# A change to a kernel

A Trainium2 kernel in raw Bass. Each change is traced through the code before it is run; then its result is given, and at the end why.

## The inputs

From the reference program:

~~~python
D_MODEL = 1024
BATCH = 1
SEQ = 512
DEPTH = 2
RET_HEADS = 4
RET_QK_DIM = D_MODEL // RET_HEADS
RET_V_DIM = 2 * RET_QK_DIM
RET_QK_W = RET_HEADS * RET_QK_DIM
RET_V_W = RET_HEADS * RET_V_DIM
RET_CHUNK = 128
ROPE_BASE = 10000.0
SB_HEADS = 16
SB_DIM = 64
SB_W = SB_HEADS * SB_DIM
SB_BLOCK = 128
D_FF = 4 * D_MODEL
N_MOD = 6
EPS = 1e-6
GN_EPS = 1e-5
IN_SPLITS = (RET_QK_W, RET_QK_W, RET_V_W, RET_V_W, SB_W, SB_W, SB_W, D_MODEL, D_MODEL)
IN_W = sum(IN_SPLITS)
kernel_name = "hybrid_retention_stickbreaking_gated_block"
_drawn_inputs = setup_inputs
def setup_inputs(seed: int = 0) -> dict:
    key = jax.random.key(seed)
    ks = jax.random.split(key, 16)
    f32 = jnp.float32
    def w(k, shape, fan_in):
        return jax.random.normal(k, shape, f32) * (fan_in ** -0.5)
    def gain(k, shape):
        return 1.0 + 0.02 * jax.random.normal(k, shape, f32)
    return {
        "x": jax.random.normal(ks[0], (BATCH, SEQ, D_MODEL), f32),
        "c": jax.random.normal(ks[1], (BATCH, D_MODEL), f32),
        "norm_mix_g": gain(ks[2], (DEPTH, D_MODEL)),
        "w_in": w(ks[3], (DEPTH, D_MODEL, IN_W), D_MODEL),
        "w_ret_out": w(ks[4], (DEPTH, RET_V_W, D_MODEL), RET_V_W),
        "w_sb_out": w(ks[5], (DEPTH, SB_W, D_MODEL), SB_W),
        "w_mix_out": w(ks[6], (DEPTH, D_MODEL, D_MODEL), D_MODEL),
        "norm_mlp_g": gain(ks[7], (DEPTH, D_MODEL)),
        "w_up": w(ks[8], (DEPTH, D_MODEL, D_FF), D_MODEL),
        "w_down": w(ks[9], (DEPTH, D_FF, D_MODEL), D_FF),
        "w_ada": w(ks[10], (DEPTH, D_MODEL, N_MOD * D_MODEL), D_MODEL),
        "b_ada": 0.02 * jax.random.normal(ks[11], (DEPTH, N_MOD * D_MODEL), f32),
        "final_g": gain(ks[12], (D_MODEL,)),
    }
def setup_inputs(seed=0):
    import zlib
    import numpy as np
    out = dict(_drawn_inputs(seed))
    spreads = {}
    factors = {'norm_mix_g': 3.283, 'norm_mlp_g': 2.876, 'final_g': 2.878}
    for name, (base, spread) in spreads.items():
        noise = np.random.default_rng([zlib.crc32(name.encode()), seed]).standard_normal(out[name].shape)
        drawn = base * np.exp(spread * noise) if base else spread * noise
        out[name] = __import__('jax').numpy.asarray(drawn.astype(out[name].dtype))
    for name, factor in factors.items():
        out[name] = (out[name] * factor).astype(out[name].dtype)
    return out
~~~

## The kernel

This version passes the check below. Parts that the changes do not touch are left out, as marked.

~~~python
import math
from contextlib import ExitStack
import numpy as np
import concourse.bass as bass
from concourse import mybir
P = 128
D = 1024
SEQ = 512
DEPTH = 2
KT = D // P
TB = SEQ // P
UNIT = 256
IN_W = 11264
RET_HEADS, RET_QK, RET_V = 4, 256, 512
SB_HEADS, SB_DIM = 16, 64
SB_GROUPS = SB_HEADS * SB_DIM // UNIT
D_FF = 4096
QUARTERS = D_FF // D
MODS = 6
SHIFT1, SCALE1, GATE1, SHIFT2, SCALE2, GATE2 = range(MODS)
EPS, GN_EPS = 1e-6, 1e-5
RQ, RK, RV, RG = 0, 1024, 2048, 4096
# ... lines 23 to 27 left out
SB_LAST = SB_LOOP + 4 * (SB_GROUPS - 1)
GB_LAST = SB_LAST + 4
SB_OUT = GB_LAST + 1
MIX = SB_OUT + 4
MLP = MIX + 4
LAYER_UNITS = MLP + 8 * QUARTERS
# ... lines 34 to 40 stand in the diff
ADA_BATCH = 4
ADA_LOOP = 3 * ADA_BATCH
assert ADA_LOOP * RET_LOOPS == ADA_UNITS and ADA_FIRST == 2 * ADA_BATCH
ADA_CREDIT = 2
def has_ada(layer, i, batch):
    return layer < DEPTH - 1 or i < RET_LOOPS - 1 or batch == 0
ADA_STEPS = ADA_UNITS + ADA_CREDIT
LO_CREDIT = 4
OFF = [0, 512, 1024, 896]
WID = [SEQ - P * j for j in range(TB)]
CAUSAL = sum(WID)
V_AT, P_AT = 2048, 6144
HALF = SEQ // 2
HALVES = (slice(0, HALF), slice(HALF, SEQ))
NORM_STEPS = 2 * KT
BIG = 3.0e38
class Chain:
    def __init__(self, eng, sem):
        self.eng, self.sem, self.base, self.count = eng, sem, 0, 0
    def mark(self, ins):
        ins.then_inc(self.sem, 1)
        self.count += 1
    def settle(self):
        self.eng.wait_ge(self.sem, self.base + self.count)
    def link(self, ins):
        self.mark(ins)
        self.settle()
def hybrid_trunk(nc, x, c, norm_mix_g, w_in, w_ret_out, w_sb_out, w_mix_out, norm_mlp_g,
# ... lines 69 to 74 left out
    with ctx:
        def sb(name, shape, dt=f32):
            return ctx.enter_context(nc.sbuf_tensor(name, shape, dt))
        def sem(name):
            return ctx.enter_context(nc.semaphore(name))
        x_T = sb("x_T", [P, KT, SEQ])
        h_hi = sb("h_hi", [P, KT, SEQ], f32r)
        h_lo = sb("h_lo", [P, KT, SEQ], f32r)
# ... lines 83 to 85 left out
        first_y = nc.alloc_sbuf_tensor_at("first_y", [P, 2, KT, SEQ], f32, offset=y_base)
        ya = sb("ya", [P, KT, SEQ])
# ... lines 88 to 90 left out
        slab = sb("slab", [P, 4 * CAUSAL])
# ... lines 92 to 101 left out
        ones = sb("ones", [P, P])
        upto = sb("upto", [P, P])
        before = sb("before", [P, P + 1])
        mod = sb("mod", [P, (DEPTH * MODS + 2) * KT])
        vecs = sb("vecs", [P, 6, KT])
        c_act = sb("c_act", [P, KT])
        ones_lane = sb("ones_lane", [P, LANE])
        lane_c = sb("lane_c", [P, 1])
        n_scale = sb("n_scale", [P, 2 * DEPTH * KT])
        n_shift = sb("n_shift", [P, 2 * DEPTH * KT])
        eps_c = sb("eps_c", [P, 1])
        gn_eps_c = sb("gn_eps_c", [P, 1])
        def part(at, *shape):
            n = math.prod(shape)
            assert at + n <= WORK
            v = work[:, at:at + n]
            if len(shape) == 2:
                v = v.rearrange("p (a b) -> p a b", a=shape[0])
            if len(shape) == 3:
                v = v.rearrange("p (a b c) -> p a b c", a=shape[0], b=shape[1])
            return v
        row_sum = part(4096, 2, SEQ)
        c_lane = part(5120, KT, LANE)
# ... lines 125 to 132 stand in the diff
        v_lo = y_lo[:, 4:8, :]
        g_ret = part(4096, TB, SEQ)
        p_ret = part(P_AT, CAUSAL)
        p_hi = y_hi[:, 4:8, :].rearrange("p a b -> p (a b)")[:, 0:CAUSAL]
        rope_t = part(8192, 2, SEQ)
        rot = part(7680, SEQ)
# ... lines 139 to 144 left out
        ada_rows = sb("ada_rows", [P, UNIT])
        v_next, v_sb = (part(at, TB, UNIT) for at in (0, 5120))
        terms = part(6144, 2, CAUSAL)
        causal_t, carry_t = slab[:, 0:CAUSAL], slab[:, CAUSAL:2 * CAUSAL]
        logits = slab[:, 2 * CAUSAL:4 * CAUSAL].rearrange("p (a n) -> p a n", a=2)
        gate_t = part(8704, SEQ)
        sg = part(0, KT, SEQ)
        merged_t = part(4096, 2, SEQ)
        relu_t = part(0, 2, SEQ)
        u_t = part(1024, 2, SEQ)
        y_T = part(2048, KT, SEQ)
        proj = ctx.enter_context(nc.psum_tensor("proj", [P, 2, SEQ], f32))
        att = ctx.enter_context(nc.psum_tensor("att", [P, 6, SEQ], f32))
# ... lines 158 to 161 left out
        def rstd_of(t):
            return att[:, t, 0:HALF]
        def scaled(g):
            return att[:, 2 + g % 2, 0:HALF]
        def tail_late(j):
            return att[:, TAIL_BANKS[j], 0:HALF]
        def turned_out(t, half):
            return att[:, (2, 0)[t - 1] + half, :] if t in (1, 2) else proj[:, half, :]
        FINAL_BANKS = (1, 4)
        def final_ms(t):
            return att[:, FINAL_BANKS[t], 0:2]
# ... lines 173 to 178 left out
        ADA_COLS = slice(UNIT, 2 * UNIT)
        def row_at(i):
            return OFF[TB - 1 - i]
        def row_wid(i):
            return P * (i + 1)
        def scores_of(a):
# ... lines 185 to 191 stand in the diff
        rows_done, rows_copied = sem("rows_done"), sem("rows_copied")
        first_turned, first_taken = sem("first_turned"), sem("first_taken")
# ... lines 194 to 199 stand in the diff
        proj_done = sem("proj_done")
        bank_free = [sem("bank_free0"), sem("bank_free1")]
        squared, sq_used, ms_done, rstd_ready = sem("squared"), sem("sq_used"), sem("ms_done"), sem("rstd_ready")
        x_normed, h_half, h_ready = sem("x_normed"), sem("h_half"), sem("h_ready")
        tail_done, tail_added = sem("tail_done"), sem("tail_added")
        qk_rotated, qk_half, qk_ready = sem("qk_rotated"), sem("qk_half"), sem("qk_ready")
        scores_done, probs_ready, ret_done = sem("scores_done"), sem("probs_ready"), sem("ret_done")
        v_half, probs_made, probs_half = sem("v_half"), sem("probs_made"), sem("probs_half")
        moments_ready, ret_rstd_ready, ret_normed = (
            sem("moments_ready"), sem("ret_rstd_ready"), sem("ret_normed"))
        ret_turned, ret_gated, sig_ready = sem("ret_turned"), sem("ret_gated"), sem("sig_ready")
        z_done, log_ready, logits_ready = sem("z_done"), sem("log_ready"), sem("logits_ready")
        weights_exp, weights_turned, weights_ready = sem("weights_exp"), sem("weights_turned"), sem("weights_ready")
        sb_done, sb_half, sb_ready = sem("sb_done"), sem("sb_half"), sem("sb_ready")
        k_half, q_half, v_now = sem("k_half"), sem("q_half"), sem("v_now")
        gate_used, merged_sum, merged_half, merged_ready = (
            sem("gate_used"), sem("merged_sum"), sem("merged_half"), sem("merged_ready"))
        u_ready, u_half, u_split = sem("u_ready"), sem("u_half"), sem("u_split")
        y_turned, y_stored, y_stored_dve = (
            sem("y_turned"), sem("y_stored"), sem("y_stored_dve"))
        dve_own, act_own = sem("dve_own"), sem("act_own")
        def tiles(w):
            return w.rearrange("l (k p) n -> p l k n", p=P)
        win_v, wret_v, wsb_v, wmix_v, wup_v, wdown_v, wada_v = map(
# ... lines 224 to 226 left out
        def _(sp):
            bias_rows = b_ada.rearrange("l (n p) -> (l n) p", p=P)
            sp.dma_start(rows[0:bias_rows.shape[0], :], bias_rows).then_inc(rows_in, 16)
            sp.dma_start(x_tok, x.rearrange("b (t p) d -> p (b t) d", p=P)).then_inc(x_in, 16)
            def load_ada(layer, i, k):
                if k < ADA_BATCH:
                    src = wada_v[:, ds(layer, 1), :, ds((ADA_FIRST + k) * UNIT + i * (ADA_LOOP * UNIT), UNIT)]
                else:
                    src = wada_v[:, ds((layer + i) % DEPTH, 1), :, ds((i + 1) % RET_LOOPS * (ADA_LOOP * UNIT) + (k - ADA_BATCH) * UNIT, UNIT)]
                sp.wait_ge(ada_summed, ADA_STEPS * layer + ADA_LOOP * i + k - 1 + ADA_CREDIT)
                sp.dma_start(ada_raw[:, k % 2:k % 2 + 1, :, :], src).then_inc(ada_in[k % 2], 16)
            def load(pair, unit, src):
# ... lines 239 to 250 stand in the diff
                l1 = ds(layer, 1)
                first = layer * LAYER_PAIRS
                def w_in_cols(col):
                    return win_v[:, l1, :, ds(col, UNIT)]
                for i in range(RET_LOOPS):
                    pair = first + RET_PAIRS * i
                    for j in range(2):
                        head_qk, head_v = (2 * i + j) * RET_QK, (2 * i + j) * RET_V
                        cols = [RQ + head_qk, RK + head_qk, RV + head_v, RV + UNIT + head_v,
                                RG + head_v, RG + UNIT + head_v]
                        for n, col in enumerate(cols):
                            if layer or i or j or n >= 2:
                                load(pair, 6 * j + n, w_in_cols(col))
                            for k in ([], [], [], [0, 1], [2], [3])[n] if has_ada(layer, i, j) else []:
                                load_ada(layer, i, ADA_BATCH * j + k)
                    for m in range(4):
                        load(pair, 12 + m, wret_v[:, l1, ds(KT * i, KT), m * UNIT:(m + 1) * UNIT])
                        for k in ([], [8, 9], [10], [11])[m] if has_ada(layer, i, 2) else []:
                            load_ada(layer, i, k)
                for n, col in enumerate([SK, SV, SQ]):
                    load(first, SB_FIRST + n, win_v[:, l1, :, col:col + UNIT])
                for g in range(SB_GROUPS - 1):
                    pair = first + 2 * g
                    for n, col in enumerate([GA - UNIT, SK, SV, SQ]):
# ... lines 275 to 287 left out
            for t in range(TB - 1):
                sp.wait_ge(y_stored_dve, t + 1)
                sp.wait_ge(y_stored, t + 1)
                sp.dma_start(out[0, t * P:(t + 1) * P, :], x_tok[:, t, :]).then_inc(out_stored, 16)
            sp.wait_ge(out_stored, 16 * TB)
        @block.gpsimd
        def _(pool):
            pool.memset(ident[:, :], 0.0).then_inc(consts_made, 1)
            pool.memset(ones[:, :], 1.0 / D).then_inc(consts_made, 1)
# ... lines 297 to 302 left out
            pool.affine_select(out=upto[:, :], in_=upto[:, :], compare_op=ALU.is_gt, fill=0.0,
                               base=0, pattern=[[1, P]], channel_multiplier=-1).then_inc(consts_made, 1)
            pool.affine_select(out=before[:, :], in_=before[:, :], compare_op=ALU.is_gt, fill=0.0,
                               base=0, pattern=[[-1, P + 1]], channel_multiplier=1).then_inc(consts_made, 1)
            pool.memset(lane_c[:, :], 0.0).then_inc(consts_made, 1)
            pool.wait_ge(consts_made, 9)
# ... lines 309 to 314 stand in the diff
                    for part_of in range(4):
                        ks = slice(2 * part_of, 2 * part_of + 2)
                        ins = pool.tensor_tensor(w_lo[:, s, ks, :], w_raw[:, s // 2, ks, P * (s % 2):P * (s % 2 + 1)],
                                                 w_hi[:, s, ks, :], ALU.subtract)
                    ins.then_inc(lo_ready, 1)
        @block.scalar
        def _(act):
            own = Chain(act, act_own)
# ... lines 323 to 327 left out
            act.activation(c_act[:, :], vecs[:, 0, :], ACT.Sigmoid).then_inc(c_sig, 1)
            act.preload_act_table_set(EXP_LN)
            def square(n, k, buffers):
                if k >= 2:
                    act.wait_ge(sq_used, 8 * n + max(2, k - 1))
                act.activation(buffers[0][:, k % 2, :], x_T[:, k, :], ACT.Square).then_inc(squared, 1 if k < 6 else 2)
            def square_half(n, k, t, buffers):
                act.wait_ge(sq_used, 8 * n + k - 1)
                act.activation(buffers[0][:, k % 2, HALVES[t]], x_T[:, k, HALVES[t]], ACT.Square).then_inc(squared, 1)
            for k in range(KT):
                if k % 2:
                    act.wait_ge(x_turned, k + 1)
                    act.activation(x_T[:, k, :], att[:, k % 6, :], ACT.Copy).then_inc(x_ready, 1)
# ... lines 341 to 344 left out
            def split_weights(pair, unit, j, part_of=None):
                s = unit % 2
                if part_of != 1:
                    act.wait_ge(raw_in[s], 16 * (pair + unit // 2 + 1))
                ks = slice(0, KT) if part_of is None else slice(KT // 2 * part_of, KT // 2 * (part_of + 1))
                ins = act.activation(w_hi[:, 2 * s + j, ks, :], w_raw[:, s, ks, P * j:P * (j + 1)], ACT.Copy)
                if part_of != 0:
                    ins.then_inc(hi_ready, 1)
# ... lines 353 to 355 left out
                act.wait_ge(bank_free[half], 2 * pair + unit + 2)
            def root(n, t):
                rstd = rstd_of(t)
                act.wait_ge(ms_done, 2 * n + t + 1)
                own.link(act.activation(rstd, rstd, ACT.Ln, bias=eps_c[:, :]))
# ... lines 361 to 367 stand in the diff
                act.activation(ret_rstd[:, 2 * t:2 * t + 2], final_ms(t), ACT.Exp, scale=-0.5).then_inc(rstd_ready, 1)
                act.wait_ge(rstd_ready, 4 * DEPTH + t + 1)
            def store_second(t, turned):
                act.wait_ge(y_turned, turned)
                act.activation(x_tok[:, t, SEQ:2 * SEQ], turned_out(t, 1), ACT.Copy,
                               scale=final_rstd(t)).then_inc(y_stored, 1)
# ... lines 374 to 383 left out
                final_root(1)
                store_second(2, 7)
                store_second(3, 8)
            def first_root():
                act.wait_ge(ms_done, 2)
# ... lines 389 to 398 stand in the diff
                    act.wait_ge(mods_ready, n)
                act.wait_ge(x_normed, NORM_STEPS * n + g + 1)
                act.activation(h_hi[:, k, HALVES[t]], scaled(g), ACT.Identity,
                               bias=n_shift[:, ds(KT * n + k, 1)]).then_inc(h_half, 1)
            def tail_first(n, pair, unit, buffers):
# ... lines 404 to 412 left out
            def norm_tail(n, pair, unit, buffers):
                tail_first(n, pair, unit, buffers)
                for g in range(NORM_STEPS):
# ... lines 416 to 422 left out
                    if 6 <= g < 10:
                        split_weights(pair, unit + 2, (g - 6) // 2, g % 2)
            def copy_ada(layer, i, batch):
                act.wait_ge(ada_added, 6 * layer + 3 * i + batch + 1)
                act.activation(ada_rows[:, :], att[:, ADA_BANK, 0:UNIT], ACT.Copy).then_inc(ada_copied, 1)
            def sigmoid(dst, src):
                ins = act.activation(dst, src, ACT.Sigmoid)
                act.preload_act_table_set(EXP_LN)
                return ins
            for layer in range(DEPTH):
# ... lines 433 to 449 stand in the diff
                        head = 4 * layer + 2 * i + j
                        u = 6 * j
                        for unit in (u, u + 1):
                            for half in range(2):
                                products(pair, unit, half)
# ... lines 455 to 459 left out
                                split_weights(pair, unit + 2, half)
                        for n in range(2):
                            act.wait_ge(qk_rotated, 2 * head + n + 1)
                            act.activation(qk_hi[:, 2 * n:2 * n + 2, :], qk[:, 2 * n:2 * n + 2, :],
                                           ACT.Copy).then_inc(qk_half, 1)
                        for unit in (u + 2, u + 3):
                            for half in range(2):
                                products(pair, unit, half)
                                col = UNIT * (unit - u - 2)
                                act.activation(v_hi[:, 2 * half:2 * half + 2, col:col + UNIT],
                                               proj[:, half, :].rearrange("p (a n) -> p a n", a=2),
                                               ACT.Copy).then_inc(v_half, 1)
                            for half in range(2):
                                split_weights(pair, unit + 2, half)
                        for n, j in enumerate((0, 1, 3, 2)):
                            act.wait_ge(probs_made, 4 * head + n + 1)
                            act.activation(p_hi[:, OFF[j]:OFF[j] + WID[j]], p_ret[:, OFF[j]:OFF[j] + WID[j]],
                                           ACT.Copy).then_inc(probs_half, 1)
                        for n in range(4):
                            if n == 2:
                                act.preload_act_table_set(EXP_LN)
                                act.wait_ge(moments_ready, head + 1)
                                own.link(act.activation(ret_rstd[:, :], moments[:, :, 1], ACT.Ln, bias=gn_eps_c[:, :],
                                                        scale=1.0 / RET_V))
                                act.activation(ret_rstd[:, :], ret_rstd[:, :], ACT.Exp,
                                               scale=-0.5).then_inc(ret_rstd_ready, 1)
# ... lines 486 to 496 left out
                def store_k(pair, unit, half):
                    products(pair, unit, half)
                    act.activation(k_hi[:, half, :], proj[:, half, :], ACT.Copy).then_inc(k_half, 1)
                def store_q(pair, unit, half):
                    products(pair, unit, half)
                    act.activation(q_hi[:, half, :], proj[:, half, :], ACT.Copy,
                                   scale=SB_DIM ** -0.5).then_inc(q_half, 1)
                    split_weights(pair, unit + 2, half)
                def store_v(pair, unit, half, to=v_next):
                    products(pair, unit, half)
                    act.activation(to[:, 2 * half:2 * half + 2, :],
                                   proj[:, half, :].rearrange("p (a n) -> p a n", a=2),
                                   ACT.Copy).then_inc(bank_free[half], 1)
# ... lines 510 to 513 left out
                def logs(n):
                    for a in range(2):
# ... lines 516 to 518 left out
                        act.activation(terms[:, a, :], terms[:, a, :], ACT.Ln, bias=1.0).then_inc(log_ready, 1)
# ... lines 520 to 522 left out
                def head_pair_out(n, tile):
                    act.wait_ge(sb_done, n + 1)
                    act.activation(y_hi[:, tile, :], att[:, SB_OUT_BANK:SB_OUT_BANK + 1, :], ACT.Copy).then_inc(sb_half, 1)
# ... lines 526 to 590 left out
                for m in range(4):
                    for half in range(2):
                        act.wait_ge(merged_sum, KT * layer + 2 * m + half + 1)
                        act.activation(h_hi[:, 2 * m + half, :], merged_t[:, half, :], ACT.Copy).then_inc(merged_half, 1)
# ... lines 595 to 604 left out
                def up(pair, f):
                    for m in range(4):
                        for half in range(2):
# ... lines 608 to 611 left out
                            act.activation(y_hi[:, k, :], u_t[:, half, :], ACT.Copy).then_inc(u_half, 1)
# ... lines 613 to 635 left out
        def _(pe):
# ... lines 637 to 640 left out
            pe.transpose(att[:, 0, 0:n_rows], rows[0:n_rows, :], ident[0:n_rows, 0:n_rows])
            pe.transpose(att[:, 0, n_rows:n_rows + 6 * KT], decay_t[0:6 * KT, 0:P],
                         ident[0:6 * KT, 0:6 * KT]).then_inc(vecs_turned, 1)
            pe.wait_ge(x_in, 16)
            for k in range(KT):
                if k == 0:
                    pe.wait_ge(vecs_ready, 1)
                if k >= 6:
                    pe.wait_ge(x_ready_dve if k % 2 == 0 else x_ready, 1)
                for t in range(TB):
# ... lines 651 to 670 stand in the diff
                pe.wait_ge(squared, 10)
                pe.matmul(att[:, 0, :], ones[:, :], at_layer[0][:, 1, :], start=False, stop=True).then_inc(ms_done, 2)
            def first_products(ks):
                for j in range(2):
                    if ks[0] == 0:
                        pe.wait_ge(lo_ready, j + 1 + LO_CREDIT)
                        pe.wait_ge(bank_free[j], 1)
                    for k in ks:
                        if j == 0:
                            pe.wait_ge(h_ready, 2 * (k + 1))
                        for m, (w, a) in enumerate(((w_hi, h_hi), (w_hi, h_lo), (w_lo, h_hi))):
                            last = pe.matmul(proj[:, j, :], w[:, j, k, :], a[:, k, :],
                                             start=k == 0 and m == 0, stop=k == KT - 1 and m == 2)
                    if ks[-1] == KT - 1:
                        last.then_inc(proj_done, 1)
# ... lines 686 to 706 stand in the diff
                    last = pe.matmul(att[LANE * q:LANE * (q + 1), ADA_BANK, 0:UNIT], ones_lane[:, :], ada_sum[:, q, :],
                                     start=True, stop=True)
                last.then_inc(ada_added, 1)
            def turn_ada(layer, i, batch):
                pe.wait_ge(ada_copied, 6 * layer + 3 * i + batch + 1)
                for j in range(2):
                    last = pe.transpose(att[:, ADA_BANK, UNIT + P * j:UNIT + P * (j + 1)],
                                        ada_rows[:, P * j:P * (j + 1)], ident[:, :])
                last.then_inc(ada_turned, 1)
            def unit_turning_ada(layer, i, pair, unit):
                half_unit(pair, unit, 0, h_hi, h_lo)
                add_ada(layer, i, 2)
                half_unit(pair, unit, 1, h_hi, h_lo)
# ... lines 720 to 767 left out
            def mean_square(n, t, buffers):
# ... lines 769 to 771 left out
                pe.matmul(rstd_of(t), ones[:, :], buffers[0][:, 1, HALVES[t]], start=False, stop=True).then_inc(ms_done, 1)
# ... lines 773 to 786 left out
            def turn_first_tokens(pair, unit):
                pe.wait_ge(x_normed, NORM_STEPS * 2 * DEPTH + KT)
# ... lines 789 to 815 left out
            def normed_unit(n, pair, unit, buffers):
                for t in range(2):
                    k0 = 0
                    for step in (1, 1, 1, 1, 1, 1, 1, 1) if t == 0 else (1, 1, 1, 1, 4):
                        for j in range(2):
# ... lines 821 to 824 left out
                            for k in range(k0, k0 + step):
                                if j == 0:
                                    pe.wait_ge(h_ready, NORM_STEPS * n + KT * t + k + 1)
# ... lines 828 to 835 left out
            for layer in range(DEPTH):
# ... lines 837 to 914 left out
                def outputs(n, tile):
                    pe.wait_ge(weights_ready, 2 * n + 2)
                    for j in range(TB):
                        for a in range(2):
                            col = 2 * SB_DIM * tile + SB_DIM * a
# ... lines 920 to 976 left out
            for k in range(KT):
                if k == KT - 1:
                    final_mean_square(1, at_layer)
                for t in (2, 3):
                    if t == 3 and k % 4 == 0:
                        pe.wait_ge(*((y_stored_dve, 1) if k == 0 else (y_stored, 1)))
                    if k >= 6:
                        pe.wait_ge(x_normed, NORM_STEPS * n + k + 3)
# ... lines 985 to 988 left out
        def _(dve):
            own = Chain(dve, dve_own)
# ... lines 991 to 1004 left out
            dve.tensor_tensor(c_act[:, :], c_act[:, :], vecs[:, 0, :], ALU.mult).then_inc(c_ready, 1)
            def add_square(n, k, buffers):
                if 1 <= k <= KT - 2:
# ... lines 1008 to 1011 left out
                    dve.tensor_tensor(sq_sum, sq[:, 0, :] if k == 1 else sq_sum, sq[:, k % 2, :],
                                      ALU.add).then_inc(sq_used, 2 if k in (1, 6) else 1)
            def add_last_square(n, t, buffers):
# ... lines 1015 to 1017 left out
                dve.tensor_tensor(sq_sum, sq_sum, buffers[0][:, 0, HALVES[t]], ALU.add).then_inc(sq_used, 1)
            def copy_x(k):
                dve.wait_ge(x_turned, k + 1)
                dve.tensor_copy(x_T[:, k, :], att[:, k % 6, :]).then_inc(x_ready_dve, 1)
            def weigh_rows(acc, raw, done):
                own.link(dve.tensor_scalar(acc, raw[:, 0, :], c_act[:, 0:1], None, ALU.mult))
                for k in range(1, KT):
                    ins = dve.scalar_tensor_tensor(acc, raw[:, k, :], c_act[:, k:k + 1], acc, ALU.mult, ALU.add)
                    if k < KT - 1:
                        own.link(ins)
                    else:
                        ins.then_inc(done, 1)
            dve.wait_ge(c_ready, 1)
            dve.tensor_copy(c_lane, c_act[:, :].rearrange("p (k n) -> p k n", n=1).to_broadcast([P, KT, LANE])
                            ).then_inc(c_spread, 1)
            for k in range(KT):
                if k % 2 == 0:
                    copy_x(k)
# ... lines 1036 to 1046 stand in the diff
                    dve.wait_ge(rstd_ready, 2)
                if k >= 2:
                    dve.wait_ge(h_ready, 2 * (k - 1))
                dve.scalar_tensor_tensor(att[:, 2 + k % 2, :], x_T[:, k, :], n_scale[:, k:k + 1], att[:, 0, :],
                                         ALU.mult, ALU.mult).then_inc(x_normed, 2)
            def first_low(k):
# ... lines 1053 to 1067 stand in the diff
                gain = vecs[:, 1 + DEPTH * which:1 + DEPTH * (which + 1), :].rearrange("p a b -> p (a b)")
                own.mark(dve.scalar_tensor_tensor(n_scale[:, ds(KT * n, KT)], mod[:, ds(shift + KT, KT)], 1.0,
                                                  gain[:, ds(layer * KT, KT)], ALU.add, ALU.mult))
                dve.tensor_copy(n_shift[:, ds(KT * n, KT)], mod[:, ds(shift, KT)]).then_inc(mods_ready, 1)
            def sum_ada(layer, i, k):
                dve.wait_ge(ada_in[k % 2], 16 * (ADA_UNITS // 2 * layer + ADA_LOOP // 2 * i + k // 2 + 1))
                weigh_rows(ada_sum[:, k % ADA_BATCH, :], ada_raw[:, k % 2, :, :], ada_summed)
            def take_ada(layer, i, batch):
                dve.wait_ge(ada_turned, 6 * layer + 3 * i + batch + 1)
                at = MODS * KT * layer + 2 * (ADA_FIRST + ADA_BATCH * batch)
                at = ds(at + i * (2 * ADA_LOOP) if batch == 0 else at + i * (MODS * KT - 2 * ADA_LOOP), 2 * ADA_BATCH)
                cols = mod[:, at].rearrange("p (q j) -> p q j", j=2)
                turned = att[:, ADA_BANK, ADA_COLS].rearrange("p (j q l) -> p q j l", j=2, l=LANE)[:, :, :, 0]
                ins = dve.tensor_tensor(cols, cols, turned, ALU.add)
                ins.then_inc(ada_taken, 1)
# ... lines 1083 to 1087 left out
            def free(ins, half):
                ins.then_inc(bank_free[half], 1)
# ... lines 1090 to 1093 left out
            def add_tail(n, j, t, pair, unit, gate_col):
# ... lines 1095 to 1098 left out
                else:
                    products(pair, unit, j)
                    dve.scalar_tensor_tensor(x, tail_late(j), gate, x, ALU.mult, ALU.add).then_inc(tail_added, 1)
            def scale_step(n, g):
# ... lines 1103 to 1105 left out
                if g >= 2:
                    dve.wait_ge(h_ready, NORM_STEPS * n + g - 1)
                dve.scalar_tensor_tensor(scaled(g), x_T[:, k, HALVES[t]], n_scale[:, ds(KT * n + k, 1)],
                                         rstd_of(t), ALU.mult, ALU.mult).then_inc(x_normed, 1)
            def low_step(n, g):
                k, t = g % KT, g // KT
                dve.wait_ge(h_half, NORM_STEPS * n + g + 1)
                dve.scalar_tensor_tensor(h_lo[:, k, HALVES[t]], scaled(g), n_shift[:, ds(KT * n + k, 1)],
                                         h_hi[:, k, HALVES[t]], ALU.add, ALU.subtract).then_inc(h_ready, 1)
# ... lines 1115 to 1132 left out
            def apply_gain(k, cols):
                dve.tensor_scalar(y_T[:, k, cols], x_T[:, k, cols], vecs[:, 5, k:k + 1], None,
                                  ALU.mult).then_inc(x_normed, 1)
            def store_first(t, turned):
                dve.wait_ge(y_turned, turned)
                dve.tensor_scalar(x_tok[:, t, 0:SEQ], turned_out(t, 0), final_rstd(t), None,
                                  ALU.mult).then_inc(y_stored_dve, 1)
# ... lines 1140 to 1161 left out
            for layer in range(DEPTH):
                first = layer * LAYER_PAIRS
                dve.sem_inc(ada_summed, ADA_CREDIT)
                for i in range(RET_LOOPS):
                    pair = first + RET_PAIRS * i
                    for h in range(2):
                        head = 4 * layer + 2 * i + h
                        u = 6 * h
                        def low_v(n):
                            half, col = n % 2, UNIT * (n // 2)
# ... lines 1172 to 1176 left out
                        for n in range(2):
# ... lines 1178 to 1186 left out
                            dve.tensor_tensor(b, b, rot, ALU.add).then_inc(qk_rotated, 1)
# ... lines 1188 to 1190 left out
                        for n in range(2):
                            dve.wait_ge(qk_half, 2 * head + n + 1)
                            dve.tensor_tensor(qk_lo[:, 2 * n:2 * n + 2, :], qk[:, 2 * n:2 * n + 2, :],
                                              qk_hi[:, 2 * n:2 * n + 2, :], ALU.subtract).then_inc(qk_ready, 1)
# ... lines 1195 to 1200 left out
                        for j in (0, 1, 3, 2):
                            dve.tensor_tensor(p_ret[:, OFF[j]:OFF[j] + WID[j]], att_flat[:, OFF[j]:OFF[j] + WID[j]],
                                              decay_t[:, 0:WID[j]], ALU.mult).then_inc(probs_made, 1)
                        for n, j in enumerate((0, 1, 3, 2)):
                            dve.wait_ge(probs_half, 4 * head + n + 1)
                            ins = dve.tensor_tensor(p_lo[:, OFF[j]:OFF[j] + WID[j]], p_ret[:, OFF[j]:OFF[j] + WID[j]],
                                                    p_hi[:, OFF[j]:OFF[j] + WID[j]], ALU.subtract)
                        ins.then_inc(probs_ready, 1)
# ... lines 1209 to 1229 left out
                        dve.tensor_tensor(moments[:, :, 1], moments[:, :, 1], mean_diff[:, :],
                                          ALU.add).then_inc(moments_ready, 1)
                        dve.wait_ge(ret_rstd_ready, head + 1)
                        for t in range(TB):
                            dve.tensor_scalar(qk[:, t, :], att[:, RET_BANKS[t], :], moments[:, t, 0:1],
                                              ret_rstd[:, t:t + 1], ALU.subtract, ALU.mult).then_inc(ret_normed, 1)
                        silu(2)
                        taken(pair, u + 5, 0)
                        for e in range(4):
# ... lines 1239 to 1244 left out
                            dve.tensor_tensor(y_lo[:, 4 * h + e, :], gated_t, y_hi[:, 4 * h + e, :],
                                              ALU.subtract).then_inc(ret_gated, 1)
# ... lines 1247 to 1263 left out
                def log_weights(n, a):
# ... lines 1265 to 1269 left out
                    dve.tensor_tensor(logits[:, a, :], scores_of(a), logits[:, a, :],
                                      ALU.subtract).then_inc(logits_ready, 1)
# ... lines 1272 to 1274 left out
                def low_output(n, tile):
                    dve.wait_ge(sb_half, n + 1)
                    dve.tensor_tensor(y_lo[:, tile, :], att[:, SB_OUT_BANK:SB_OUT_BANK + 1, :], y_hi[:, tile, :],
                                      ALU.subtract).then_inc(sb_ready, 1)
# ... lines 1279 to 1299 left out
                def group(pair, g, at, last):
                    n = 8 * layer + 2 * g
                    for half in range(2):
                        log_weights(n, half)
                        taken(pair, at, half)
                        dve.tensor_tensor(ya[:, ds(2 * g + half, 1), :], ya[:, ds(2 * g + half, 1), :],
                                          gate_t.rearrange("p (a n) -> p a n", a=1), ALU.mult).then_inc(gate_used, 1)
# ... lines 1307 to 1328 left out
                for m in range(7):
                    for half in range(2):
                        k = 2 * (m % 4) + half
                        if m < 4:
# ... lines 1333 to 1335 left out
                            dve.tensor_tensor(merged_t[:, half, :], merged_t[:, half, :], ya[:, k, :],
                                              ALU.add).then_inc(merged_sum, 1)
                            dve.wait_ge(merged_half, KT * layer + k + 1)
                            dve.tensor_tensor(h_lo[:, k, :], merged_t[:, half, :], h_hi[:, k, :],
                                              ALU.subtract).then_inc(merged_ready, 1)
# ... lines 1341 to 1344 left out
                def quarter(pair, f, last):
                    for m in range(4):
                        for half in range(2):
# ... lines 1348 to 1352 left out
                            dve.tensor_tensor(u_t[:, half, :], relu_t[:, half, :], relu_t[:, half, :],
                                              ALU.mult).then_inc(u_ready, 1)
                            dve.wait_ge(u_half, n + 1)
                            dve.tensor_tensor(y_lo[:, k, :], u_t[:, half, :], y_hi[:, k, :],
                                              ALU.subtract).then_inc(u_split, 1)
# ... lines 1358 to 1398 left out
~~~

## The check

Each version is built for the chip and then run in the instruction-level simulator with its race detector on. The run must end, and the outputs must be finite and agree with the reference within bounds. A version can fail by a data race, a semaphore race, a deadlock, NaN or inf, wrong values, a read of memory that it has not written, or a refusal by the build. The simulator fills memory that was never written with NaN and refuses most reads of bytes that still belong to an earlier tile. The race detector takes semaphore waits and drains, with what follows from them, as order. Queue order serves between TensorE's matmuls and transposes, except in the row-tile case below; on another engine it does not order a compute instruction's write after an earlier compute instruction's read, whatever the distance. It also counts as data races, when nothing orders them, two engines on one PSUM bank and 32-partition quadrant, reads included; two matmuls from different row tiles of one tiling mode into one bank and quadrant; and two Pool instructions in which different Q7 cores both read or both write the same 16 partitions, the cores being counted from each operand's start partition. A wait on an engine's compute instruction covers its earlier compute instructions. Most reads of SBUF or PSUM bytes last written under another tensor's name are refused, padding included.

## Change 1, to the kernel above

~~~diff
--- before.py
+++ after.py
@@ -34,7 +34,7 @@
 LAYER_PAIRS = LAYER_UNITS // 2
 UNITS = DEPTH * LAYER_UNITS
 ADA_FIRST = 2 * D // UNIT
-FIRST_PAIRS = ADA_FIRST // 2
+FIRST_PIECES = ((1, 0, 2), (0, 0, 4), (1, 2, 2), (0, 4, 4), (1, 4, 2), (1, 6, 2))
 LANES = 4
 LANE = P // LANES
 ADA_UNITS = MODS * D // UNIT
@@ -125,8 +125,11 @@
         rows = part(8192, P)
         ada_raw = slab[:, 0:2 * KT * UNIT].rearrange("p (s k n) -> p s k n", s=2, k=KT)
         ada_sum = slab[:, 2 * KT * UNIT:(2 * KT + ADA_BATCH) * UNIT].rearrange("p (s n) -> p s n", s=ADA_BATCH)
-        first_raw = (part(0, KT, SEQ), slab[:, 0:KT * SEQ].rearrange("p (k n) -> p k n", k=KT),
-                     first_y[:, 0, :, :], first_y[:, 1, :, :])
+        slab_pair = slab[:, 0:2 * KT * UNIT].rearrange("p (s k n) -> p s k n", s=2, k=KT)
+        y_pair = first_y[:, 1, :, :].rearrange("p a b -> p (a b)").rearrange("p (s k n) -> p s k n", s=2, k=KT)
+        first_raw = (slab_pair[:, 0, :, :], part(0, KT, SEQ), slab_pair[:, 1, :, :],
+                     first_y[:, 0, :, :], y_pair[:, 0, :, :], y_pair[:, 1, :, :])
+        x_rooted = part(0, 4, SEQ)
         x_tok = ya[:, :, :].rearrange("p a b -> p (a b)").rearrange("p (t d) -> p t d", t=TB)
         qk = part(0, 4, SEQ)
         qk_hi = y_hi[:, 4:8, :]
@@ -185,7 +188,7 @@
             return att_flat[:, 3 * a * SEQ:3 * a * SEQ + CAUSAL]
         rows_in, consts_in = sem("rows_in"), sem("consts_in")
         x_in, out_stored = sem("x_in"), sem("out_stored")
-        first_in = [sem(f"first_in{i}") for i in range(FIRST_PAIRS)]
+        first_in = [sem(f"first_in{i}") for i in range(len(FIRST_PIECES))]
         ada_in = [sem("ada_in0"), sem("ada_in1")]
         ada_summed, ada_added, ada_copied = sem("ada_summed"), sem("ada_added"), sem("ada_copied")
         ada_turned, ada_taken = sem("ada_turned"), sem("ada_taken")
@@ -194,6 +197,7 @@
         decay_in, rope_in = sem("decay_in"), sem("rope_in")
         raw_in = [sem("raw_in0"), sem("raw_in1")]
         consts_made, vecs_turned, vecs_ready = sem("consts_made"), sem("vecs_turned"), sem("vecs_ready")
+        ya_cleared = sem("ya_cleared")
         x_turned, x_ready, x_ready_dve = sem("x_turned"), sem("x_ready"), sem("x_ready_dve")
         c_sig, c_ready, c_spread, mods_ready = sem("c_sig"), sem("c_ready"), sem("c_spread"), sem("mods_ready")
         hi_ready, lo_ready = sem("hi_ready"), sem("lo_ready")
@@ -239,12 +243,11 @@
                 s = unit % 2
                 sp.wait_ge(lo_ready, 4 * pair + 2 * unit - 2 + LO_CREDIT)
                 sp.dma_start(w_raw[:, s:s + 1, :, :], src).then_inc(raw_in[s], 16)
-            for i in range(FIRST_PAIRS):
-                for part_of in range(2):
-                    col = part_of * D + i * UNIT
-                    sp.dma_start(first_raw[i][:, :, part_of * UNIT:(part_of + 1) * UNIT],
-                                 wada_v[:, 0:1, :, col:col + UNIT].rearrange("p l k n -> p (l k) n")).then_inc(first_in[i], 16)
-                if i == 0:
+            for i, (which, tile, n) in enumerate(FIRST_PIECES):
+                col = which * D + tile * P
+                sp.dma_start(first_raw[i], wada_v[:, 0:1, :, col:col + n * P].rearrange("p l k n -> p (l k) n")
+                             ).then_inc(first_in[i], 16)
+                if i == 1:
                     load(0, 0, win_v[:, 0:1, :, RQ:RQ + UNIT])
             load(0, 1, win_v[:, 0:1, :, RK:RK + UNIT])
             for layer in range(DEPTH):
@@ -309,6 +312,8 @@
             for g in range(LANES):
                 pool.memset(lane_c[LANE * g:LANE * g + 1, :], 1.0).then_inc(consts_made, 1)
             pool.sem_inc(lo_ready, LO_CREDIT)
+            pool.wait_ge(x_turned, KT)
+            pool.memset(ya[:, :, :], 0.0).then_inc(ya_cleared, 1)
             with pool.Fori(0, UNITS // 2) as v:
                 for s in range(4):
                     pool.wait_ge(hi_ready, 4 * v + s + 1)
@@ -361,7 +366,8 @@
                 act.activation(rstd, rstd, ACT.Exp, scale=-0.5).then_inc(rstd_ready, 1)
             def copy_rows(i):
                 act.wait_ge(rows_done, i + 1)
-                act.activation(row_sum[:, i % 2, :], att[:, 4 + i % 2, :], ACT.Copy).then_inc(rows_copied, 1)
+                cols = P * FIRST_PIECES[i][2]
+                act.activation(row_sum[:, i % 2, 0:cols], att[:, 4 + i % 2, 0:cols], ACT.Copy).then_inc(rows_copied, 1)
             def final_root(t):
                 act.wait_ge(ms_done, 4 * DEPTH + t + 1)
                 own.link(act.activation(final_ms(t), final_ms(t), ACT.Ln, bias=eps_c[:, :]))
@@ -389,10 +395,14 @@
                 own.link(act.activation(att[:, 0, :], att[:, 0, :], ACT.Ln, bias=eps_c[:, :]))
                 act.activation(att[:, 0, :], att[:, 0, :], ACT.Exp, scale=-0.5).then_inc(rstd_ready, 2)
             def first_high(k):
-                act.wait_ge(first_taken, k // 2 + 1)
+                act.wait_ge(first_taken, 2 if k < 4 else 5 if k < 6 else 6)
                 act.wait_ge(x_normed, 2 * (k + 1))
-                act.activation(h_hi[:, k, :], att[:, 2 + k % 2, :], ACT.Identity,
-                               bias=n_shift[:, k:k + 1]).then_inc(h_half, 2)
+                if k < 4:
+                    act.activation(h_hi[:, k, :], att[:, 2 + k % 2, :], ACT.Identity,
+                                   bias=n_shift[:, k:k + 1]).then_inc(h_half, 2)
+                else:
+                    act.activation(h_hi[:, k, :], x_rooted[:, k - 4, :], ACT.Identity,
+                                   bias=n_shift[:, k:k + 1], scale=n_scale[:, k:k + 1]).then_inc(h_half, 2)
             def high_half(n, g):
                 k, t = g % KT, g // KT
                 if g == 0:
@@ -433,17 +443,23 @@
                 first = layer * LAYER_PAIRS
                 if layer == 0:
                     copy_rows(0)
-                    for j in range(2):
-                        split_weights(0, 0, j)
+                    copy_rows(1)
+                    split_weights(0, 0, 0)
                     first_root()
-                    for i in range(1, FIRST_PAIRS):
-                        for k in (2 * i - 2, 2 * i - 1):
-                            first_high(k)
-                        copy_rows(i)
+                    split_weights(0, 0, 1)
+                    copy_rows(2)
+                    for k in range(4):
+                        first_high(k)
+                    copy_rows(3)
+                    copy_rows(4)
+                    for k in (4, 5):
+                        first_high(k)
+                    copy_rows(5)
                     act.dma_start(rope_t, rope).then_inc(rope_in, 16)
-                    for j in range(2):
-                        split_weights(0, 1, j)
-                        first_high(KT - 2 + j)
+                    split_weights(0, 1, 0)
+                    for k in (6, 7):
+                        first_high(k)
+                    split_weights(0, 1, 1)
                 for i in range(RET_LOOPS):
                     pair = first + RET_PAIRS * i
                     for j in range(2):
@@ -651,20 +667,24 @@
                     last = pe.transpose(att[:, k % 6, t * P:(t + 1) * P], x_tok[:, t, k * P:(k + 1) * P], ident[:, :])
                 last.then_inc(x_turned, 1)
             def first_rows(i):
-                pe.wait_ge(first_in[i], 32)
+                pe.wait_ge(first_in[i], 16)
+                cols = P * FIRST_PIECES[i][2]
                 for k in range(KT):
                     g = k % LANES
-                    last = pe.matmul(att[LANE * g:LANE * (g + 1), 4 + i % 2, :], c_lane[:, k, :], first_raw[i][:, k, :],
+                    last = pe.matmul(att[LANE * g:LANE * (g + 1), 4 + i % 2, 0:cols], c_lane[:, k, :], first_raw[i][:, k, :],
                                      start=k < LANES, stop=k >= LANES)
                 last.then_inc(rows_done, 1)
-            def first_turn(i):
-                pe.wait_ge(rows_copied, i + 1)
-                if i > 0:
-                    pe.wait_ge(first_taken, i)
-                for b in range(4):
-                    last = pe.matmul(att[:, 1, 4 * i + b:4 * i + b + 1], row_sum[:, i % 2, P * b:P * (b + 1)],
-                                     lane_c[:, :], start=True, stop=True)
-                last.then_inc(first_turned, 1)
+            def first_turn(*pieces):
+                pe.wait_ge(rows_copied, pieces[-1] + 1)
+                if pieces[0] > 0:
+                    pe.wait_ge(first_taken, pieces[0])
+                for i in pieces:
+                    which, tile, n = FIRST_PIECES[i]
+                    for b in range(n):
+                        at = KT * which + tile + b
+                        last = pe.matmul(att[:, 1, at:at + 1], row_sum[:, i % 2, P * b:P * (b + 1)],
+                                         lane_c[:, :], start=True, stop=True)
+                last.then_inc(first_turned, len(pieces))
             def first_mean_square():
                 pe.wait_ge(sq_used, 8)
                 pe.matmul(att[:, 0, :], ones[:, :], at_layer[1], start=True, stop=False)
@@ -686,21 +706,30 @@
             pe.wait_ge(c_spread, 1)
             for k, ready in ((4, x_ready_dve), (5, x_ready)):
                 pe.wait_ge(ready, k // 2 + 1)
+            def keep_pace():
+                pe.matmul(att[:, 5, :], ones[:, :], x_T[:, 0, :], start=True, stop=True)
             first_rows(0)
+            first_rows(1)
             pe.wait_ge(x_ready, 4)
-            first_turn(0)
             first_mean_square()
-            for i in range(1, FIRST_PAIRS):
-                first_rows(i)
-                if i < FIRST_PAIRS - 1:
-                    first_products([2 * i - 2])
-                    first_turn(i)
-                    first_products([2 * i - 1])
-                else:
-                    first_turn(i)
-                    first_products([2 * i - 2])
-                    first_products([2 * i - 1])
-            first_products([KT - 2, KT - 1])
+            first_turn(0, 1)
+            keep_pace()
+            first_rows(2)
+            keep_pace()
+            first_turn(2)
+            keep_pace()
+            first_products([0])
+            first_products([1])
+            first_rows(3)
+            first_products([2])
+            first_rows(4)
+            first_products([3])
+            first_turn(3, 4)
+            first_rows(5)
+            first_products([4])
+            first_turn(5)
+            for k in range(5, KT):
+                first_products([k])
             def add_ada(layer, i, batch):
                 pe.wait_ge(ada_summed, ADA_STEPS * layer + ADA_LOOP * i + ADA_BATCH * (batch + 1) + ADA_CREDIT)
                 for q in range(ADA_BATCH):
@@ -1036,11 +1065,15 @@
                 add_square(0, k - 1, at_layer)
             def take_first(i):
                 dve.wait_ge(first_turned, i + 1)
-                cols = slice(2 * i, 2 * i + 2)
-                scale = mod[:, KT + 2 * i:KT + 2 * i + 2]
-                own.link(dve.scalar_tensor_tensor(scale, att[:, 1, 4 * i + 2:4 * i + 4], 1.0, scale, ALU.add, ALU.add))
-                own.link(dve.tensor_tensor(n_scale[:, cols], scale, vecs[:, 1, cols], ALU.mult))
-                dve.tensor_tensor(n_shift[:, cols], att[:, 1, 4 * i:4 * i + 2], mod[:, cols], ALU.add).then_inc(first_taken, 1)
+                which, tile, n = FIRST_PIECES[i]
+                cols = slice(tile, tile + n)
+                if which == 0:
+                    ins = dve.tensor_tensor(n_shift[:, cols], att[:, 1, cols], mod[:, cols], ALU.add)
+                else:
+                    scale = slice(KT + tile, KT + tile + n)
+                    own.link(dve.scalar_tensor_tensor(mod[:, scale], att[:, 1, scale], 1.0, mod[:, scale], ALU.add, ALU.add))
+                    ins = dve.tensor_tensor(n_scale[:, cols], mod[:, scale], vecs[:, 1, cols], ALU.mult)
+                ins.then_inc(first_taken, 1)
                 dve.wait_ge(first_taken, i + 1)
             def first_scale(k):
                 if k == 0:
@@ -1053,15 +1086,39 @@
                 dve.wait_ge(h_half, 2 * (k + 1))
                 dve.scalar_tensor_tensor(h_lo[:, k, :], att[:, 2 + k % 2, :], n_shift[:, k:k + 1], h_hi[:, k, :],
                                          ALU.add, ALU.subtract).then_inc(h_ready, 2)
-            for i in range(FIRST_PAIRS):
-                take_first(i)
-                ks = (2 * i, 2 * i + 1)
+            def first_rooted(k):
+                dve.tensor_tensor(x_rooted[:, k - 4, :], x_T[:, k, :], att[:, 0, :], ALU.mult).then_inc(x_normed, 2)
+            def first_whole(k):
+                if k >= 6:
+                    dve.wait_ge(h_ready, 2 * (k - 1))
+                own.mark(dve.tensor_scalar(att[:, 2 + k % 2, :], x_rooted[:, k - 4, :], n_scale[:, k:k + 1],
+                                           n_shift[:, k:k + 1], ALU.mult, ALU.add))
+            def first_rest(k):
+                own.settle()
+                dve.wait_ge(h_half, 2 * (k + 1))
+                dve.tensor_tensor(h_lo[:, k, :], att[:, 2 + k % 2, :], h_hi[:, k, :], ALU.subtract).then_inc(h_ready, 2)
+            def first_upper(ks):
+                for k in ks:
+                    first_whole(k)
+                for k in ks:
+                    first_rest(k)
+            take_first(0)
+            take_first(1)
+            for ks in ((0, 1), (2, 3)):
                 for k in ks:
                     first_scale(k)
-                for k in ks:
-                    first_low(k)
-                for k in ks:
-                    dve.memset(ya[:, k, :], 0.0)
+                first_low(ks[0])
+                if ks[0] == 0:
+                    take_first(2)
+                first_low(ks[1])
+            for k in range(4, KT):
+                first_rooted(k)
+            take_first(3)
+            take_first(4)
+            first_upper((4, 5))
+            take_first(5)
+            first_upper((6, 7))
+            dve.wait_ge(ya_cleared, 1)
             def scale_and_shift(layer, which):
                 n = 2 * layer + which
                 shift = layer * (MODS * KT) + KT * (SHIFT1, SHIFT2)[which]
~~~

### Trace

1. Hunks in order.
- `FIRST_PIECES` replaces `FIRST_PAIRS`: six pieces (kind, tile, width) instead of four.
- `first_raw` is re-cut over slab, work[0:4096] and `first_y`; `x_rooted` is work[0:2048].
- `first_in` has six semaphores; `ya_cleared` is new.
- SP issues one DMA per piece; `load(0, 0)` follows piece 1.
- Pool clears `ya` after `x_turned`.
- ACT: `copy_rows` copies `cols` columns; `first_high` has a second form for k >= 4; the start order is new.
- PE: `first_rows`, `first_turn(*pieces)`, `keep_pace` into att bank 5, a new order.
- DVE: `take_first` by kind, `first_rooted`, `first_whole`, `first_rest`; the `ya` memsets go.

2. Buffers and shapes. Widths are 256, 512, 256, 512, 256, 256. Pieces 0 and 2 use `slab_pair`, 2*8*256 = 4096 of slab's 5120 columns. Piece 1 uses `part(0, KT, SEQ)`, piece 3 `first_y[:, 0]`, pieces 4 and 5 the halves of the other `first_y` block. Each destination is [P, 8, n*128], equal to its source. The scale pieces cover tiles 0-1, 2-3, 4-5, 6-7 and the shift pieces 0-3, 4-7: all sixteen columns. The union of memory is the one the old pieces filled without a wait, and every piece is read under the name it was written with.

3. Does `ada_raw` overwrite slab too early? `load_ada` at k=0 waits `ada_summed` 1, which comes from `dve.sem_inc(ada_summed, ADA_CREDIT)` after `take_first(5)`. That wait follows `first_turn(5)`, so every `first_rows` is past.

4. PE row banks. `first_rows(i)` writes bank 4 + i%2: 4, 5, 4, 5, 4, 5. The first two follow the waits for x copies 4 and 5. `first_turn(0, 1)` waits `rows_copied` 2, so `keep_pace` into bank 5 and `first_rows(2)` into bank 4 find ACT's reads done. Two more `keep_pace` calls use bank 5 before `first_rows(3)`; ACT reads it again only at `rows_done` 4. `first_rows(4)` follows `rows_copied` 3, and `first_rows(5)` follows `rows_copied` 5. The overlapping writes are TensorE against TensorE: `keep_pace` has full K, `first_rows` differs by column tile only, so no row tiles conflict. Each lane starts its own quadrant, and the Trainium skill's PSUM page clears bits per bank and quadrant, so `start=k < LANES` is sound.

5. Are `ones` and `x_T[:, 0, :]` ready for `keep_pace`? `x_ready_dve` 3 was waited, and x_T tile 0 is the first of those copies. `ones` was read by `first_mean_square` just before.

6. `row_sum`. `copy_rows(2)` overwrites slot 0 at `rows_done` 3, behind `first_turn(0, 1)` on PE. `copy_rows(3)` follows it as well, `copy_rows(4)` sits behind `first_turn(2)`, and `copy_rows(5)` behind `first_turn(3, 4)`. Only `0:cols` is read, exactly what was copied.

7. Bank 1. `first_turn` waits `first_taken` 0, 2, 3, 5 for its four calls, so DVE has read every previous piece. The increments 2, 1, 2, 1 give totals 2, 3, 5, 6. `take_first(0)` passes only at 2, `take_first(3)` only at 5. Columns are `KT * which + tile + b`: shift 0-7, scale 8-15, the columns `take_first` reads. The earlier x copy out of bank 1 is covered by `pe.wait_ge(x_ready, 4)`.

8. First half of the norm. DVE runs scale 0, 1, low 0, `take_first(2)`, low 1, scale 2, 3, low 2, 3. n_scale 0-1 comes from piece 0, 2-3 from piece 2, shift 0-3 from piece 1; ACT waits `first_taken` 2 for k < 4. Could `take_first(2)` block? It needs `copy_rows(2)`, which ACT issues before `first_high(0)`, and `first_taken` 2, already reached. No cycle.

9. `first_rooted` writes x_rooted over piece 1's bytes. PE's read of piece 1 precedes `first_turned` 2, waited in `take_first(1)`. Does `first_whole(4)` see finished data? `take_first(3)` and `take_first(4)` lie between, each ending with `dve.wait_ge(first_taken, i + 1)` on a later DVE instruction, and a wait covers earlier ones. That supplies the completion wait for this same-engine read after write.

10. Suspicion: `first_whole(4)` writes bank 2 with no `h_ready` wait, while `first_low(2)` read bank 2 on the same engine, and queue order does not serve. The chain must be found elsewhere. `take_first(3)` needs `first_turned` 4, given by `first_turn(3, 4)`, which PE issues after `first_products([3])`, which waits `h_ready` 8. That is `first_low(3)` complete, so banks 2 and 3 are both free. For k=6, 7 the waits are `h_ready` 10 and 12, matching `first_rest(4)` and `first_rest(5)`. ACT does not touch these banks for k >= 4.

11. Second half values. ACT forms `n_scale * x_rooted + n_shift`, rounded into h_hi; DVE forms the same in fp32 and subtracts. `first_high(4)` needs `first_taken` 5, `first_high(6)` needs 6: pieces 4 and 5. `x_normed` and `h_half` still total 16. `own.mark` then `own.settle` covers the PSUM value before `first_rest`. This part's share of the DVE own count stays 8: four links and four marks.

12. Progress at the end. PE: rows 5, products 4 (`h_ready` 10), turn 5. DVE reaches `first_rest(4)` after ACT's `first_high(4)`, which precedes `copy_rows(5)`. ACT `split_weights(0, 1, 0)` needs raw_in[1], released by the credit. Splits stay in order 0, 1, 2, 3 for Pool, and `lo_ready` 6 for j=1 comes after `split_weights(0, 0, 1)`. No deadlock.

13. Reuse of x_rooted as `qk`: ACT's last read is covered by `h_half` 16 in `first_rest(7)`, and DVE's reads by settle. rope's DMA comes after `copy_rows(5)`, later in the order than the `rows` transpose.

14. Pool's `ya` memset. `x_turned` 8 orders it after every x_tok transpose and, through PE's `x_in` wait, after the input DMA. DVE waits `ya_cleared` before the layers. One question remains: the `lane_c` one-row memsets start at partitions 32, 64, 96, so core 0 writes there, while the `ya` memset uses cores 2, 4, 6. They need order through `x_turned`. PE waits `vecs_ready` before the transposes, but PE's wait on `consts_made` lies in left-out lines. No later printed PE wait on it stands before `first_turn` reads `lane_c`, so an early wait is plausible, though not shown.

15. Weighing. No printed line gives a fault. The riskiest new access is `first_whole(4)` into bank 2, closed by `pe.wait_ge(h_ready, 2 * (k + 1))` ahead of `first_turn(3, 4)`; the remaining doubt is the Pool core order in step 14. The forecast is a pass.

Verdict before the run: it passes the check (chance of passing: 77 in 100).

### Result

The version passed the check. It also gave the right result on a Trainium2 chip.

## Why change 1 passed

A near version failed with a data race:

~~~text
RaceCondition: Single-core race (core 0)
WRITE(n_scale) without proper synchronization with prior op READ(n_scale) which is Activation instruction #31, but this WRITE is only synchronized with Activation instructions through #30.
Prior Instruction I-656 : ACT Activation out=[dt.float32r@h_hi_set+2048:[[4096, 128], [1, 512]]] in=[dt.float32@work_set:[[9216, 128], [1, 512]], dt.float32@n_shift_set+4:[[32, 128], [1, 1]], dt.float32@n_scale_set+4:[[32, 128], [1, 1]], 0] func=ActivationFunctionType.Identity  update:S[h_half]+=2
[cut]
~~~

From that version to this one:

~~~diff
--- before.py
+++ after.py
@@ -396,5 +396,5 @@
                 act.activation(att[:, 0, :], att[:, 0, :], ACT.Exp, scale=-0.5).then_inc(rstd_ready, 2)
             def first_high(k):
-                act.wait_ge(first_taken, 4 if k >= 4 else 2)
+                act.wait_ge(first_taken, 2 if k < 4 else 5 if k < 6 else 6)
                 act.wait_ge(x_normed, 2 * (k + 1))
                 if k < 4:
@@ -402,6 +402,4 @@
                                    bias=n_shift[:, k:k + 1]).then_inc(h_half, 2)
                 else:
-                    if k >= 6:
-                        act.wait_ge(first_taken, 6)
                     act.activation(h_hi[:, k, :], x_rooted[:, k - 4, :], ACT.Identity,
                                    bias=n_shift[:, k:k + 1], scale=n_scale[:, k:k + 1]).then_inc(h_half, 2)
~~~

The easiest place to break is the new ACT form in `first_high`, which for k >= 4 reads `n_scale` itself through `scale=n_scale[:, k:k + 1]`. Before the change only DVE read those columns at this point.

`FIRST_PIECES` splits the columns. Piece 3, `(0, 4, 4)`, gives shift 4-7, piece 4, `(1, 4, 2)`, gives scale 4-5, and piece 5 gives scale 6-7. `first_taken` reaches 4 after piece 3, 5 after piece 4 and 6 after piece 5. `x_normed` does not help: DVE issues every `first_rooted` before `take_first(3)`.

The near version waited `4 if k >= 4 else 2`, one piece short for k = 4 and 5. Its message names an ACT instruction that writes `h_hi_set+2048`, that is k = 4 (4*512), and reads `n_scale_set+4`. The cut message does not print the writing instruction; likely it is `take_first(4)` writing `n_scale[:, 4:6]`. "Only through #30" fits: `copy_rows(4)` stands directly before `first_high(4)`, so it is likely #30.

`act.wait_ge(first_taken, 2 if k < 4 else 5 if k < 6 else 6)` orders each read after its write. It blocks nothing, because `copy_rows(4)` and `copy_rows(5)` stand ahead of the reads that need them. The deciding rule comes from the check and the message: accesses to the same bytes on two engines, one of them a write, need an ordering wait.

The trace in hindsight. Step 11 decided it: "`first_high(4)` needs `first_taken` 5, `first_high(6)` needs 6: pieces 4 and 5". That is the line whose shortfall failed in the near version, though the trace gave it one sentence and named `first_whole(4)` as riskiest instead. Recounted, `x_normed` and `h_half` do total 16, and this part's share of the DVE own count is 4 + 4 = 8.

Step 14 rested on left-out lines, the PE wait on `consts_made`. The pass settles for the simulator that the `lane_c` and `ya` memsets on Pool raise no race there. The right result on the chip is one run and does not prove that order.

To carry over. When a change makes another engine read a parameter directly, and that parameter is now produced in separately counted pieces, check that the reader's wait reaches the count of the piece that writes the very column it reads, not just the piece before it.
